# A change to a kernel

A Trainium2 kernel in Tile for eight cores. Each change is traced through the code before it is run; then its result is given, and at the end why.

## The inputs

From the reference program:

~~~python
D_MODEL = 1024
BATCH = 1
SEQ = 1024
DEPTH = 1
FOX_HEADS = 8
FOX_HEAD_DIM = 64
FOX_WIDTH = FOX_HEADS * FOX_HEAD_DIM
Q_BLOCK = 128
GLA_HEADS = 4
GLA_KEY_DIM = 64
GLA_VAL_DIM = 128
GLA_K_WIDTH = GLA_HEADS * GLA_KEY_DIM
GLA_V_WIDTH = GLA_HEADS * GLA_VAL_DIM
GLA_GATE_RANK = 16
GLA_TAU = 16.0
GLA_CHUNK = 64
POOL_WINDOWS = (2, 4, 8, 16)
POOL_GROUPS = len(POOL_WINDOWS)
POOL_GROUP_DIM = 128
POOL_WIDTH = POOL_GROUPS * POOL_GROUP_DIM
N_BRANCHES = 3
RMS_EPS = 1e-6
IN_SPLITS = (FOX_WIDTH, FOX_WIDTH, FOX_WIDTH, FOX_HEADS,
             GLA_K_WIDTH, GLA_K_WIDTH, GLA_V_WIDTH, GLA_GATE_RANK,
             POOL_WIDTH,
             FOX_WIDTH, GLA_V_WIDTH, POOL_WIDTH,
             N_BRANCHES * D_MODEL)
IN_WIDTH = sum(IN_SPLITS)
kernel_name = 'hybrid_fox_gla_pool_gated_block'
_drawn_inputs = setup_float32
def setup_float32(seed: int = 0) -> dict:
    key = jax.random.key(0)
    ks = jax.random.split(key, 18)
    f32 = jnp.float32
    def nrm(k, shape, std):
        return jax.random.normal(k, shape, f32) * std
    return {
        'x': nrm(ks[0], (BATCH, SEQ, D_MODEL), 1.0),
        'c': nrm(ks[1], (BATCH, D_MODEL), 1.0),
        'w_ada': nrm(ks[2], (DEPTH, D_MODEL, 3 * D_MODEL), 0.5 * D_MODEL ** -0.5),
        'b_ada': nrm(ks[3], (DEPTH, 3 * D_MODEL), 0.01),
        'g_pre': 1.0 + nrm(ks[4], (DEPTH, D_MODEL), 0.1),
        'g_post': 1.0 + nrm(ks[5], (DEPTH, D_MODEL), 0.1),
        'w_in': nrm(ks[6], (DEPTH, D_MODEL, IN_WIDTH), D_MODEL ** -0.5),
        'b_forget': 2.0 + nrm(ks[7], (DEPTH, FOX_HEADS), 0.5),
        'w_gla_gate': nrm(ks[8], (DEPTH, GLA_GATE_RANK, GLA_K_WIDTH), GLA_GATE_RANK ** -0.5),
        'b_gla_gate': nrm(ks[9], (DEPTH, GLA_K_WIDTH), 0.1),
        'g_gla_norm': 1.0 + nrm(ks[10], (DEPTH, GLA_V_WIDTH), 0.1),
        'w_pool': nrm(ks[11], (DEPTH, POOL_GROUPS, POOL_GROUP_DIM, POOL_GROUP_DIM), POOL_GROUP_DIM ** -0.5),
        'pool_scale': 1.0 + nrm(ks[12], (DEPTH, POOL_WIDTH), 0.1),
        'w_br_fox': nrm(ks[13], (DEPTH, FOX_WIDTH, D_MODEL), FOX_WIDTH ** -0.5),
        'w_br_gla': nrm(ks[14], (DEPTH, GLA_V_WIDTH, D_MODEL), GLA_V_WIDTH ** -0.5),
        'w_br_pool': nrm(ks[15], (DEPTH, POOL_WIDTH, D_MODEL), POOL_WIDTH ** -0.5),
        'w_out': nrm(ks[16], (DEPTH, D_MODEL, D_MODEL), D_MODEL ** -0.5),
    }
def setup_float32(seed=0):
    import zlib
    import numpy as np
    out = dict(_drawn_inputs(seed))
    spreads = {}
    factors = {'b_ada': 4.411, 'b_gla_gate': 5.77, 'g_gla_norm': 2.82, 'pool_scale': 3.156}
    for name, (base, spread) in spreads.items():
        noise = np.random.default_rng([zlib.crc32(name.encode()), seed]).standard_normal(out[name].shape)
        drawn = base * np.exp(spread * noise) if base else spread * noise
        out[name] = jnp.asarray(drawn.astype(out[name].dtype))
    for name, factor in factors.items():
        out[name] = (out[name] * factor).astype(out[name].dtype)
    return out
def setup_inputs():
    return {k: jnp.asarray(v).astype(jnp.bfloat16) for k, v in setup_float32(0).items()}
~~~

## The kernel

This version passes the check below. Lines that stand in the diff are not repeated here, as marked.

~~~python
import numpy as np
import ml_dtypes
# ... lines 3 to 8 stand in the diff
ALU = mybir.AluOpType
AX = mybir.AxisListType
GROUPS = [list(range(8))]
HEAD = ("core_a", "core_b")
ALLAX = ("core_a", "core_b", "hbm")
O_FQ, O_FK, O_FV, O_FF = 0, 512, 1024, 1536
O_GQ, O_GK, O_GV, O_LR = 1544, 1800, 2056, 2568
O_PU = 2584
O_ZF, O_ZG, O_ZP = 3096, 3608, 4120
O_M = 4632
def input_shard_spec():
    return {
        "w_ada": (None, None, ALLAX),
        "b_ada": (None, ALLAX),
        "b_forget": (None, ALLAX),
        "w_gla_gate": (None, None, HEAD),
        "b_gla_gate": (None, HEAD),
        "g_gla_norm": (None, ALLAX),
        "w_pool": (None, HEAD, None, "hbm"),
        "pool_scale": (None, ALLAX),
    }
def _consts():
    idx = np.arange(128)
    ident = np.eye(128, dtype=np.float32)
    mask_s = np.where(idx[None, :] > idx[:, None], -1e30, 0.0)
    mask_t = mask_s.T
    tri = (idx[:, None] <= idx[None, :]).astype(np.float32)
    ones = np.ones((128, 128), np.float32)
    sel = np.zeros((128, 3, 128), np.float32)
    for k, r in enumerate((5, 6, 7)):
        sel[r, k, :] = 1.0
    cb = np.concatenate([ident, mask_s, mask_t, tri, ones, sel.reshape(128, 384)], axis=1)
    cf = np.concatenate([tri, ones, ident[:, :8]], axis=1)
    bands = np.zeros((4, 128, 2, 144), np.float32)
    for g, w in enumerate((2, 4, 8, 16)):
        tp = idx[:, None]
        t = np.arange(144)[None, :]
        win = ((t - w < tp) & (tp <= t)).astype(np.float32)
        eye = (tp == t).astype(np.float32)
        bands[g, :, 0] = win / np.minimum(t + 1, w) - eye
        bands[g, :, 1] = win / w - eye
    b16 = ml_dtypes.bfloat16
    return cb.astype(b16), cf.astype(np.float32), bands.reshape(4 * 128, 288).astype(b16)
def kernel(tc, ins, outs):
    nc = tc.nc
    out = outs[0]
    x, w_in = ins["x"], ins["w_in"]
    cb_np, cf_np, band_np = _consts()
    cb_d = nc.inline_tensor(cb_np, name="cb_const")
    cf_d = nc.inline_tensor(cf_np, name="cf_const")
    band_d = nc.inline_tensor(band_np, name="band_const")
    pid = nc.partition_id()
    head = pid // 2
# ... lines 62 to 73 stand in the diff
        bada = cp.tile([128, 3], BF, name="bada")
        cb = cp.tile([128, 8 * 128], BF, name="cb")
        ident = cp.tile([128, 128], BF, name="ident")
        cf = cp.tile([128, 264], F32, name="cf")
        band = cp.tile([128, 2, 144], BF, name="band")
        gpre = cp.tile([128, 8], BF, name="gpre")
        bfor = cp.tile([128, 1], BF, name="bfor")
        bgla = cp.tile([128, 1], BF, name="bgla")
        ggla = cp.tile([128, 1], BF, name="ggla")
        pscale = cp.tile([64, 1], BF, name="pscale")
        wgate = cp.tile([128, 128], BF, name="wgate")
        wpool = cp.tile([128, 64], BF, name="wpool")
        ident = ident[:]
        mask_s = cb[:, 128:256]
        mask_t = cb[:, 256:384]
        tri = cb[:, 384:512]
        ones = cb[:, 512:640]
        CT = 464
        CN = 321
        wh = cp.tile([128, 8, CT], BF, name="wh")
        wn = cp.tile([128, 8, CN], BF, name="wn")
        hT = cp.tile([128, 8, 1024], BF, name="hT")
        hT_own = cp.tile([128, 8, 128], BF, name="hT_own")
        nat = cp.tile([128, 8, 384], BF, name="nat")
        wbr = cp.tile([128, 3, 4, 1024], BF, name="wbr")
        oga = [cp.tile([128, 4, 128], BF, name=f"oga{b}") for b in range(3)]
        macc = cp.tile([128, 8, 128], BF, name="macc")
        wmp = st.enter_context(tc.sbuf_pool(name="wmp", bufs=3, reuse_waits="tile"))
        wp = st.enter_context(tc.sbuf_pool(name="work", bufs=1, reuse_waits="tile"))
        def f4(name):
            return wp.tile([128, 1024], F32, name=name, tag="f4", bufs=4)
        def tmp(name):
            return wp.tile([128, 1024], BF, name=name, tag="tmp", bufs=3)
        def big16(name):
            return wmp.tile([128, 8, 1024], BF, name=name, tag="big16")
        xs = big16("xs")
        wada = wp.tile([128, 8, 384], BF, name="wada", tag="ada")
        nc.scalar.preload_act_table_set("natural_log_exp_and_others")
        nc.scalar.dma_start(out=c_col[:], in_=ins["c"][0, :].rearrange("(k p) -> p k", p=128), allow_slow_non_contiguous=True)
        nc.sync.dma_start(out=wada[:], in_=ins["w_ada"][0].rearrange("(k p) c -> p k c", p=128))
        nc.scalar.dma_start(out=ident, in_=cb_d[:, 0:128])
        nc.scalar.dma_start(out=bada[:], in_=ins["b_ada"][0, :].rearrange("(s p) -> p s", p=128), allow_slow_non_contiguous=True)
        def load_x(i):
            nc.sync.dma_start(out=xs[:, i, :], in_=x[0, i * 128:(i + 1) * 128, :])
        def wcols(dst, off, n):
            nc.sync.dma_start(
                out=dst,
                in_=w_in[0, :, bass.ds(off, n)].rearrange("(k p) c -> p k c", p=128),
                allow_slow_non_contiguous=True,
            )
        for i in range(4):
            load_x(i)
        nc.sync.dma_start(out=gpre[:], in_=ins["g_pre"][0, :].rearrange("(k p) -> p k", p=128), allow_slow_non_contiguous=True)
        wcols(wh[:, :, 128:192], O_ZP + pid * 64, 64)
        wcols(wh[:, :, 192:208], O_LR, 16)
        wcols(wn[:, :, 320:321], O_FF + pid, 1)
        wcols(wn[:, :, 256:320], O_FV + pid * 64, 64)
        wcols(wn[:, :, 128:192], O_GV + head * 128 + (64 - half * 64), 64)
        wcols(wn[:, :, 192:256], O_GV + pid * 64, 64)
        wcols(wn[:, :, 0:128], O_PU + head * 128, 128)
        for i in range(4, 8):
            load_x(i)
        nc.sync.dma_start(out=bgla[0:64, :], in_=ins["b_gla_gate"][0, :].unsqueeze(1))
        nc.sync.dma_start(out=bgla[64:128, :], in_=ins["b_gla_gate"][0, :].unsqueeze(1))
        nc.sync.dma_start(out=wgate[64:80, 0:64], in_=ins["w_gla_gate"][0])
        nc.sync.dma_start(out=wgate[64:80, 64:128], in_=ins["w_gla_gate"][0])
        nc.sync.dma_start(out=bfor[:], in_=ins["b_forget"][:, :].to_broadcast([128, 1]))
        wcols(wh[:, :, 208:272], O_FQ + pid * 64, 64)
        wcols(wh[:, :, 272:336], O_FK + pid * 64, 64)
        nc.sync.dma_start(out=cf[:], in_=cf_d[:])
        wcols(wh[:, :, 336:400], O_ZF + pid * 64, 64)
        wcols(wh[:, :, 400:464], O_ZG + pid * 64, 64)
        nc.sync.dma_start(out=cb[:], in_=cb_d[:])
        wcols(wh[:, :, 0:64], O_GQ + head * 64, 64)
        wcols(wh[:, :, 64:128], O_GK + head * 64, 64)
        nc.sync.dma_start(out=band[:], in_=band_d[bass.ds(head * 128, 128), :].rearrange("p (a b) -> p a b", a=2))
        nc.sync.dma_start(out=wpool[:], in_=ins["w_pool"][0, 0])
        nc.sync.dma_start(out=ggla[64:128, :], in_=ins["g_gla_norm"][0, :].unsqueeze(1))
        nc.sync.dma_start(out=pscale[:], in_=ins["pool_scale"][0, :].unsqueeze(1))
        wms = {}
        def load_wm(b):
            wms[b] = big16("wm")
            c0 = O_M + (2, 1, 0)[b] * 1024
            for k in range(0, 8, 4):
                nc.sync.dma_start(out=wms[b][:, k:k + 4, :], in_=w_in[0, k * 128:(k + 4) * 128, c0:c0 + 1024].rearrange("(k p) c -> p k c", p=128))
        def load_wbr(b):
            nc.sync.dma_start(out=wbr[:, b], in_=ins[("w_br_pool", "w_br_gla", "w_br_fox")[b]][0].rearrange("(p j) d -> p j d", j=4))
        for b in range(3):
            load_wm(b)
        for b in range(3):
            load_wbr(b)
        gpost = wp.tile([128, 1024], BF, name="gpost")
        x_own = wp.tile([128, 1024], BF, name="x_own")
        nc.sync.dma_start(out=gpost[:], in_=ins["g_post"][:, :].to_broadcast([128, 1024]))
        nc.sync.dma_start(out=x_own[:], in_=x[0, bass.ds(pid * 128, 128), :])
        e_c = cp.tile([128, 8], F32, name="e_c")
        r_c = cp.tile([128, 8], F32, name="r_c")
        sc = cp.tile([128, 8], BF, name="sc")
        mcol = cp.tile([128, 3], F32, name="mcol")
        modc = cp.tile([128, 8, 3], F32, name="modc")
        acol = cp.tile([128, 8], F32, name="acol")
        ssq = cp.tile([128, 8], F32, name="ssq")
        rstd = cp.tile([128, 8], F32, name="rstd")
        lnt = cp.tile([128, 8], F32, name="lnt")
        eps = cp.tile([128, 1], F32, name="eps")
        nc.gpsimd.memset(eps[:], 1e-6)
        modf = modc[:].rearrange("p r s -> p (r s)")
        ET = mybir.EngineType
        with tc.manual_schedule(engines={ET.Activation, ET.DVE}):
            nc.scalar.activation(e_c[:], c_col[:], ACTF.Exp, scale=-1.0)
            nc.vector.tensor_scalar(e_c[:], e_c[:], 1.0, None, ALU.add)
            nc.vector.reciprocal(r_c[:], e_c[:])
            nc.vector.tensor_tensor(sc[:], r_c[:], c_col[:], ALU.mult)
            pts = {}
            xn = {}
            def sumsq(i, eng):
                junk = f4("junk")
                if eng is nc.scalar:
                    nc.scalar.activation(junk[:], xs[:, i, :], ACTF.Square, accum_out=ssq[:, i:i + 1])
                else:
                    eng.scalar_tensor_tensor(junk[:], xs[:, i, :], 1.0, xs[:, i, :], ALU.mult, ALU.mult, accum_out=ssq[:, i:i + 1])
            def stat(g):
                sl = slice(2 * g, 2 * g + 2)
                nc.scalar.activation(lnt[:, sl], ssq[:, sl], ACTF.Ln, scale=1.0 / 1024, bias=eps[:])
                nc.scalar.activation(rstd[:, sl], lnt[:, sl], ACTF.Exp, scale=-0.5)
            def norm(i, eng):
# ... lines 200 to 214 stand in the diff
                    if k % 4 == 3:
                        nc.scalar.activation(hs, hs, ACTF.Identity, scale=acol[:, k:k + 1], bias=modf[:, k:k + 1])
                    else:
                        nc.vector.tensor_scalar(hs, hs, acol[:, k:k + 1], modf[:, k:k + 1], ALU.mult, ALU.add)
            V, A = nc.vector, nc.scalar
            qa = wp.tile([128, 1024], BF, name="qa")
            ka = wp.tile([128, 1024], BF, name="ka")
            ff = cp.tile([128, 8], F32, name="ff")
            sgn = cp.tile([128, 1], F32, name="sgn")
            zer = cp.tile([128, 8], F32, name="zer")
            lfx = cp.tile([128, 8], F32, name="lfx")
            gsc = cp.tile([128, 1], F32, name="gsc")
            eps4 = cp.tile([128, 1], F32, name="eps4")
            bglaf = cp.tile([128, 1], F32, name="bglaf")
# ... lines 229 to 238 stand in the diff
            with tc.collective(replica_groups=GROUPS, shared_outs=[modc[:]], sems=1) as cc:
                (recv,) = cc.sems
                inc = cc.remote_dma_broadcast_einops(modc[:], mcol[:], remote_sem=recv, repeat="R p f -> S p R f")
                cc.wait_inc(recv, inc, acquire=[modc[:]])
            G = nc.gpsimd
            G.memset(qa[64:96, :], 0.0)
            G.memset(qa[64:66, :], 1.0)
            G.memset(ka[64:96, :], 0.0)
            G.memset(ka[96:97, :], 1.0)
            G.memset(nat[:, :, 320:384], 1.0)
            G.memset(sgn[0:64, :], -1.0 / 16)
# ... lines 250 to 262 stand in the diff
            norm(0, V)
            norm(1, V)
            trans(0)
            trans(1)
            stat(1)
            norm(2, V)
            norm(3, V)
            trans(2)
            trans(3)
            evac(0, V)
            evac(1, A)
            evac(2, V)
# ... lines 275 to 289 stand in the diff
                    col = (q * 4 + e) * 128
# ... lines 291 to 303 stand in the diff
            norm(5, V)
            trans(4)
            trans(5)
            stat(3)
            norm(6, V)
# ... lines 309 to 349 stand in the diff
            nc.tensor.matmul(p_f[:, 0:8], cf[:, 0:128], lf[:], start=True, stop=False)
            nc.tensor.matmul(p_f[:, 0:8], cf[:, 128:256], lfx[:], start=False, stop=True)
# ... lines 352 to 370 stand in the diff
            mid = cum[0:64, :, 63]
            V.tensor_copy(dif[:, 0, 0:1], cum[0:64, 0, 127:128])
            V.tensor_tensor(dif[:, 0, 1:8], cum[0:64, 1:8, 127], cum[0:64, 0:7, 127], ALU.subtract)
# ... lines 374 to 456 stand in the diff
            og_f = wp.tile([64, 1024], BF, name="og_f")
# ... lines 458 to 535 stand in the diff
                        dt = q * 4 + e
# ... lines 537 to 566 stand in the diff
~~~

## The check

Each version is built for the chip and then run in the instruction-level simulator with its race detector on. The run must end, and the outputs must be finite and agree with the reference within bounds. A version can fail by a data race, a semaphore race, a deadlock, NaN or inf, wrong values, a read of memory that it has not written, or a refusal by the build. The simulator fills memory that was never written with NaN and refuses most reads of bytes that still belong to an earlier tile. Tile gives a tile its slot at its first write; tiles of one tag take their slots in the order in which the code first writes them, while other ready work may be reordered; a deadlock over slots is found when the kernel is built.

## Change 1, to the kernel above

~~~diff
--- before.py
+++ after.py
@@ -3,6 +3,8 @@
 from contextlib import ExitStack
 import concourse.bass as bass
 from concourse import mybir
+from concourse.libnrt import get_dma_mask_from_physical
+from concourse.replica_groups import PhysicalAddress, logical_to_physical_core_id
 BF = mybir.dt.bfloat16
 F32 = mybir.dt.float32
 ACTF = mybir.ActivationFunctionType
@@ -62,12 +64,9 @@
     half = pid % 2
     with (
         tc.sbuf_pool(name="const", bufs=1) as cp,
-        tc.psum_pool(name="pbig", bufs=3) as pbig,
-        tc.psum_pool(name="psm", bufs=2) as psm,
+        tc.psum_pool(name="psm", bufs=8) as psm,
         ExitStack() as st,
     ):
-        def big():
-            return pbig.tile([128, 1024], F32, name="big")
         def small():
             return psm.tile([128, 512], F32, name="small")
         c_col = cp.tile([128, 8], BF, name="c_col")
@@ -200,15 +199,15 @@
                 xn[i] = wp.tile([128, 1024], BF, name="xn", tag="xn", bufs=4)
                 eng.tensor_scalar(xn[i][:], xs[:, i, :], rstd[:, i:i + 1], None, ALU.mult)
             def trans(i):
-                pts[i] = psm.tile([128, 8, 128], BF, name="small") if i % 2 and i < 4 else pbig.tile([128, 16, 128], BF, name="big")
+                pts[i] = psm.tile([128, 8, 128], BF, name="small")
                 for k in range(8):
                     nc.tensor.transpose(pts[i][:, k, :], xn[i][:, k * 128:(k + 1) * 128], ident)
             def evac(i, eng):
                 dst = hT[:, :, i * 128:(i + 1) * 128]
                 if eng is nc.scalar:
-                    nc.scalar.copy(dst, pts[i][:, 0:8, :])
+                    nc.scalar.copy(dst, pts[i][:])
                 else:
-                    eng.tensor_copy(dst, pts[i][:, 0:8, :])
+                    eng.tensor_copy(dst, pts[i][:])
             def modulate(h):
                 for k in range(8):
                     hs = hT[:, k, h * 512:(h + 1) * 512]
@@ -229,10 +228,12 @@
             nbgla = cp.tile([128, 1], F32, name="nbgla")
             bforf = cp.tile([128, 1], F32, name="bforf")
             pscf = cp.tile([64, 1], F32, name="pscf")
-            psm_mod = big()
+            psm_mod = small()
             for s in range(3):
                 for k in range(8):
                     nc.tensor.matmul(psm_mod[:, s:s + 1], wada[:, k, s * 128:(s + 1) * 128], sc[:, k:k + 1], start=(k == 0), stop=(k == 7))
+            for k in range(8):
+                nc.tensor.matmul(small()[:, 0:384], wada[:, k, 0:128], wada[:, k, :], start=True, stop=True)
             sumsq(0, A)
             sumsq(1, V)
             nc.vector.tensor_tensor(mcol[:], psm_mod[:, 0:3], bada[:], ALU.add)
@@ -250,13 +251,12 @@
             G.memset(sgn[64:128, :], 1.0 / 16)
             G.memset(zer[:], 0.0)
             G.memset(lfx[:], 0.0)
-            G.memset(gsc[0:64, :], 0.5)
             G.memset(eps4[:], 4e-6)
             G.tensor_copy(bglaf[:], bgla[:])
             G.tensor_scalar(nbgla[:], bgla[:], -1.0, None, ALU.mult)
             G.tensor_copy(bforf[:], bfor[:])
-            G.tensor_scalar(pscf[:], pscale[:], 0.5, None, ALU.mult)
-            G.tensor_scalar(gsc[64:128, :], ggla[64:128, :], 0.5, None, ALU.mult)
+            G.tensor_copy(pscf[:], pscale[:])
+            G.tensor_copy(gsc[64:128, :], ggla[64:128, :])
             stat(0)
             sumsq(2, A)
             sumsq(3, V)
@@ -275,15 +275,20 @@
             evac(3, A)
             nc.vector.scalar_tensor_tensor(acol[:], modf[:, 8:16], 1.0, gpre[:], ALU.add, ALU.mult)
             modulate(0)
-            def proj_h(ps, c0, c1, h):
+            def proj(c0, c1, h):
+                ps = small()
                 for k in range(8):
-                    nc.tensor.matmul(ps[0:c1 - c0, h * 512:(h + 1) * 512], wh[:, k, c0:c1], hT[:, k, h * 512:(h + 1) * 512], start=(k == 0), stop=(k == 7))
+                    nc.tensor.matmul(ps[0:c1 - c0, :], wh[:, k, c0:c1], hT[:, k, h * 512:(h + 1) * 512], start=(k == 0), stop=(k == 7))
+                return ps
             def nat_block(t):
                 ps = small()
                 for k in range(8):
                     nc.tensor.matmul(ps[:, 0:321], hT[:, k, t * 128:(t + 1) * 128], wn[:, k, :], start=(k == 0), stop=(k == 7))
-                V.tensor_copy(ff[:, t:t + 1], ps[:, 320:321])
                 A.copy(nat[:, t, 0:320], ps[:, 0:320])
+                if t < 6:
+                    V.tensor_copy(ff[:, t:t + 1], ps[:, 320:321])
+                else:
+                    A.copy(ff[:, t:t + 1], ps[:, 320:321])
             def filler(b, q):
                 ps = small()
                 for e in range(4):
@@ -291,13 +296,12 @@
                     for k in range(8):
                         nc.tensor.matmul(ps[:, e * 128:(e + 1) * 128], wms[b][:, k, col:col + 128], hT_own[:, k, :], start=(k == 0), stop=(k == 7))
                 V.tensor_copy(tg[:, b, q * 4:(q + 1) * 4, :], ps[:].rearrange("p (a b) -> p a b", a=4))
-            p_zl = big()
             glr = wp.tile([128, 1024], BF, name="glr")
-            proj_h(p_zl, 128, 208, 0)
+            p_zl = proj(128, 208, 0)
             sumsq(4, A)
             sumsq(5, V)
             stat(2)
-            A.copy(glr[0:80, 0:512], p_zl[0:80, 0:512])
+            A.copy(glr[0:80, 0:512], p_zl[0:80, :])
             sumsq(6, A)
             sumsq(7, V)
             norm(4, V)
@@ -309,41 +313,42 @@
             norm(7, V)
             trans(6)
             trans(7)
-            nat_block(0)
             evac(4, V)
             evac(5, A)
-            nat_block(1)
+            nat_block(0)
             evac(6, V)
             evac(7, A)
+            nat_block(1)
             modulate(1)
             nat_block(2)
             nat_block(3)
-            proj_h(p_zl, 128, 208, 1)
-            A.copy(glr[0:80, 512:1024], p_zl[0:80, 512:1024])
-            p_gl = big()
-            for h in range(2):
-                nc.tensor.matmul(p_gl[:, h * 512:(h + 1) * 512], wgate[64:80, :], glr[64:80, h * 512:(h + 1) * 512], start=True, stop=True)
+            p_zl = proj(128, 208, 1)
+            A.copy(glr[0:80, 512:1024], p_zl[0:80, :])
             ga = f4("ga")
             gm = f4("gm")
-            A.activation(ga[:], p_gl[:], ACTF.Abs, bias=bglaf[:])
-            A.activation(gm[:], p_gl[:], ACTF.Relu, scale=-1.0, bias=nbgla[:])
+            for h in range(2):
+                hs = slice(h * 512, (h + 1) * 512)
+                p_gl = small()
+                nc.tensor.matmul(p_gl[:], wgate[64:80, :], glr[64:80, hs], start=True, stop=True)
+                A.activation(ga[:, hs], p_gl[:], ACTF.Abs, bias=bglaf[:])
+                A.activation(gm[:, hs], p_gl[:], ACTF.Relu, scale=-1.0, bias=nbgla[:])
             V.tensor_copy(hT_own[:], hT[:, :, bass.ds(pid * 128, 128)])
             nat_block(4)
             A.activation(ga[:], ga[:], ACTF.Exp, scale=-1.0)
             nat_block(5)
             A.activation(ga[:], ga[:], ACTF.Ln, bias=1.0)
-            nat_block(6)
-            nat_block(7)
             cum = f4("cum")[:].rearrange("p (a b) -> p a b", a=8)
             cumf = cum.rearrange("p a b -> p (a b)")
             V.tensor_tensor_scan(cumf, gm[:], ga[:], 0.0, ALU.add, ALU.add)
+            nat_block(6)
+            nat_block(7)
             fa = cp.tile([128, 8], F32, name="fa")
             fm = cp.tile([128, 8], F32, name="fm")
             lf = cp.tile([128, 8], F32, name="lf")
             A.activation(fa[:], ff[:], ACTF.Abs, bias=bforf[:])
-            V.tensor_scalar(fm[:], ff[:], bforf[:], 0.0, ALU.add, ALU.min)
             A.activation(fa[:], fa[:], ACTF.Exp, scale=-1.0)
             A.activation(fa[:], fa[:], ACTF.Ln, bias=1.0)
+            V.tensor_scalar(fm[:], ff[:], bforf[:], 0.0, ALU.add, ALU.min)
             V.tensor_tensor(lf[:], fm[:], fa[:], ALU.subtract)
             V.tensor_tensor_scan(lfx[:, 1:8], lf[:, 0:7], zer[:, 0:7], 0.0, ALU.add, ALU.add)
             p_f = small()
@@ -352,19 +357,53 @@
             hl = cp.tile([128, 8, 2], BF, name="hl")
             V.tensor_scalar(hl[:, :, 0], p_f[:, 0:8], -1.0, None, ALU.mult)
             V.scalar_tensor_tensor(hl[:, :, 1], p_f[:, 0:8], -1.0, hl[:, :, 0], ALU.mult, ALU.subtract)
-            p_fqk = big()
-            proj_h(p_fqk, 208, 336, 0)
-            proj_h(p_fqk, 208, 336, 1)
-            p_hl = big()
-            for i in range(8):
-                nc.tensor.matmul(p_hl[0:2, i * 128:(i + 1) * 128], hl[:, i, :], ident, start=True, stop=True)
-            A.copy(ka[64:66, :], p_hl[0:2, :])
-            A.mul(qa[0:64, :], p_fqk[0:64, :], 0.125)
-            A.copy(ka[0:64, :], p_fqk[64:128, :])
+            for h in range(2):
+                hs = slice(h * 512, (h + 1) * 512)
+                p_fqk = proj(208, 336, h)
+                A.mul(qa[0:64, hs], p_fqk[0:64, :], 0.125)
+                A.copy(ka[0:64, hs], p_fqk[64:128, :])
+            for h in range(2):
+                p_hl = small()
+                for i in range(4):
+                    nc.tensor.matmul(p_hl[0:2, i * 128:(i + 1) * 128], hl[:, 4 * h + i, :], ident, start=True, stop=True)
+                A.copy(ka[64:66, h * 512:(h + 1) * 512], p_hl[0:2, :])
             rel = f4("rel")[:].rearrange("p (a b) -> p a b", a=8)
             V.tensor_tensor(rel, cum, cum[:, :, 63:64].to_broadcast([128, 8, 128]), ALU.subtract)
             relf = rel.rearrange("p a b -> p (a b)")
+            nm = cp.tile([128, 8], BF, name="nm")
+            nm2 = cp.tile([128, 4, 2], F32, name="nm2")
+            def s_pass(i):
+                w = (i + 1) * 128
+                for hh, h in enumerate(range(0, w, 512)):
+                    ps = small()
+                    e = min(w, h + 512)
+                    diag = e == w
+                    nc.tensor.matmul(ps[:, 0:e - h], qa[0:66, i * 128:(i + 1) * 128], ka[0:66, h:e], start=True, stop=not diag, skip_group_check=True)
+                    if diag:
+                        nc.tensor.matmul(ps[:, w - 128 - h:w - h], ident, mask_s, start=False, stop=True, skip_group_check=True)
+                    dst = nm[:, i:i + 1] if i < 4 else nm2[:, i - 4, hh:hh + 1]
+                    V.tensor_reduce(dst, ps[:, 0:e - h], AX.X, ALU.max, negate=True)
+            def nm_row(h):
+                p_nm = small()
+                for i in range(4):
+                    nc.tensor.matmul(p_nm[0:1, i * 128:(i + 1) * 128], nm[:, 4 * h + i:4 * h + i + 1], ident, start=True, stop=True)
+                A.copy(qa[96:97, h * 512:(h + 1) * 512], p_nm[0:1, :])
+            pT = [wp.tile([128, 1024 - j * 128], BF, name=f"pT{j}") for j in range(8)]
+            def st_pass(j, h):
+                lo = j * 128
+                a, e = max(lo, h * 512), (h + 1) * 512
+                ps = small()
+                diag = a == lo
+                nc.tensor.matmul(ps[:, 0:e - a], ka[0:97, lo:lo + 128], qa[0:97, a:e], start=True, stop=not diag, skip_group_check=True)
+                if diag:
+                    nc.tensor.matmul(ps[:, 0:128], ident, mask_t, start=False, stop=True, skip_group_check=True)
+                A.activation(pT[j][:, a - lo:e - lo], ps[:, 0:e - a], ACTF.Exp)
+            for i in range(4):
+                s_pass(i)
             V.tensor_scalar(relf, relf, -1280.0, 1280.0, ALU.max, ALU.min)
+            A.activation(relf, relf, ACTF.Exp, scale=sgn[:])
+            nm_row(0)
+            p_qk = [proj(0, 128, h) for h in range(2)]
             dif = cp.tile([64, 3, 8], F32, name="dif")
             dec = cp.tile([64, 3, 8], F32, name="dec")
             last = cum[0:64, :, 127]
@@ -374,83 +413,53 @@
             V.tensor_tensor(dif[:, 1, :], last, mid, ALU.subtract)
             V.tensor_copy(dif[:, 2, 0:1], cum[0:64, 0, 63:64])
             V.tensor_tensor(dif[:, 2, 1:8], cum[0:64, 1:8, 63], cum[0:64, 0:7, 127], ALU.subtract)
-            A.activation(relf, relf, ACTF.Exp, scale=sgn[:])
             A.activation(dec[:], dif[:], ACTF.Exp, scale=-1.0 / 16)
-            A.preload_act_table_set("exp_and_others")
-            nm = cp.tile([128, 8], BF, name="nm")
-            def s_pass(i):
-                w = (i + 1) * 128
-                ps = small() if i < 4 else big()
-                for h in range(0, w, 512):
-                    e = min(w, h + 512)
-                    diag = e == w
-                    nc.tensor.matmul(ps[:, h:e], qa[0:66, i * 128:(i + 1) * 128], ka[0:66, h:e], start=True, stop=not diag, skip_group_check=True)
-                    if diag:
-                        nc.tensor.matmul(ps[:, w - 128:w], ident, mask_s, start=False, stop=True, skip_group_check=True)
-                V.tensor_reduce(nm[:, i:i + 1], ps[:, 0:w], AX.X, ALU.max, negate=True)
-            p_z = big()
-            proj_h(p_z, 336, 464, 0)
-            proj_h(p_z, 336, 464, 1)
-            thz = f4("thz")
-            thp = f4("thp")
-            szp = wp.tile([64, 1024], BF, name="szp")
-            sz = wp.tile([128, 1024], BF, name="sz")
-            tg = wp.tile([128, 3, 8, 128], BF, name="tg", tag="ada")
-            for i in range(4):
-                s_pass(i)
-            A.activation(thz[:], p_z[:], ACTF.Tanh, scale=0.5)
-            V.scalar_tensor_tensor(sz[:], thz[:], 1.0, p_z[:], ALU.add, ALU.mult)
-            A.activation(thp[0:64, :], glr[0:64, :], ACTF.Tanh, scale=0.5)
             for i in range(4, 8):
                 s_pass(i)
-            p_qk = big()
-            proj_h(p_qk, 0, 128, 0)
-            proj_h(p_qk, 0, 128, 1)
-            p_nm = big()
-            for i in range(8):
-                nc.tensor.matmul(p_nm[0:1, i * 128:(i + 1) * 128], nm[:, i:i + 1], ident, start=True, stop=True)
-            A.copy(qa[96:97, :], p_nm[0:1, :])
+            V.tensor_tensor(nm[:, 4:8], nm2[:, :, 0], nm2[:, :, 1], ALU.min)
+            for j in range(4):
+                st_pass(j, 0)
+            nm_row(1)
+            tg = wp.tile([128, 3, 8, 128], BF, name="tg", tag="ada")
+            dT = tmp("dT")
+            for h in range(2):
+                p_d = small()
+                for i in range(4 * h, 4 * h + 4):
+                    o = (i % 4) * 128
+                    nc.tensor.matmul(p_d[:, o:o + 128], nat[:, i, 0:128], band[:, min(i, 1), 0:128], start=(o == 0), stop=True, skip_group_check=True)
+                    if i:
+                        nc.tensor.matmul(p_d[:, o:o + 16], nat[:, i - 1, 0:128], band[:, min(i - 1, 1), 128:144], start=False, stop=True, skip_group_check=True)
+                A.copy(dT[:, h * 512:(h + 1) * 512], p_d[:])
             qq = wp.tile([64, 1024], BF, name="qq")
             kk = wp.tile([64, 1024], BF, name="kk")
-            V.scalar_tensor_tensor(qq[:], p_qk[0:64, :], 0.125, relf[0:64, :], ALU.mult, ALU.mult)
-            V.tensor_tensor(kk[:], p_qk[64:128, :], relf[64:128, :], ALU.mult)
-            V.tensor_scalar(sz[:], sz[:], gsc[:], None, ALU.mult)
-            pT = [wp.tile([128, 1024 - j * 128], BF, name=f"pT{j}") for j in range(8)]
-            def st_pass(j):
-                lo = j * 128
-                base = 0 if j < 4 else 512
-                ps = big() if j < 4 else small()
-                first = True
-                for h in range(2):
-                    a, e = max(lo, h * 512), (h + 1) * 512
-                    if a >= e:
-                        continue
-                    nc.tensor.matmul(ps[:, a - base:e - base], ka[0:97, lo:lo + 128], qa[0:97, a:e], start=True, stop=not first, skip_group_check=True)
-                    if first:
-                        nc.tensor.matmul(ps[:, lo - base:lo - base + 128], ident, mask_t, start=False, stop=True, skip_group_check=True)
-                    first = False
-                A.activation(pT[j][:], ps[:, lo - base:1024 - base], ACTF.Exp)
-            filler(0, 0)
+            for h in range(2):
+                hs = slice(h * 512, (h + 1) * 512)
+                V.tensor_tensor(kk[:, hs], p_qk[h][64:128, :], relf[64:128, hs], ALU.mult)
+                V.scalar_tensor_tensor(qq[:, hs], p_qk[h][0:64, :], 0.125, relf[0:64, hs], ALU.mult, ALU.mult)
+            for j in range(8):
+                st_pass(j, 1)
             p_kt = psm.tile([128, 8, 64], BF, name="small")
             for c in range(8):
                 nc.tensor.transpose(p_kt[:, c, :], kk[:, c * 128:(c + 1) * 128], cb[0:64, 0:64])
             kkn = wp.tile([128, 8, 64], BF, name="kkn")
             V.tensor_copy(kkn[:], p_kt[:])
-            for j in range(4):
-                st_pass(j)
-            p_u = big()
-            for c in range(8):
-                nc.tensor.matmul(p_u[0:64, c * 128:(c + 1) * 128], kkn[:, c, :], nat[:, c, 128:256], start=True, stop=True)
             ub = f4("ub")[0:64, :].rearrange("p (a b) -> p a b", a=8)
-            V.tensor_tensor(ub, p_u[0:64, :].rearrange("p (a b) -> p a b", a=8), dec[:, 1, :].unsqueeze(2).to_broadcast([64, 8, 128]), ALU.mult)
-            for j in range(4, 8):
-                st_pass(j)
+            scm = tmp("scm")[:].rearrange("p (a b) -> p a b", a=8)
+            for h in range(2):
+                cs = slice(4 * h, 4 * h + 4)
+                p_u = small()
+                for c in range(4 * h, 4 * h + 4):
+                    nc.tensor.matmul(p_u[0:64, (c % 4) * 128:(c % 4 + 1) * 128], kkn[:, c, :], nat[:, c, 128:256], start=True, stop=True)
+                V.tensor_tensor(ub[:, cs, :], p_u[0:64, :].rearrange("p (a b) -> p a b", a=4), dec[:, 1, cs].unsqueeze(2).to_broadcast([64, 4, 128]), ALU.mult)
+                p_sc = small()
+                for c in range(4 * h, 4 * h + 4):
+                    nc.tensor.matmul(p_sc[:, (c % 4) * 128:(c % 4 + 1) * 128], kk[:, c * 128:(c + 1) * 128], qq[:, c * 128:(c + 1) * 128], start=True, stop=True)
+                V.tensor_tensor(scm[:, cs, :], p_sc[:].rearrange("p (a b) -> p a b", a=4), tri.unsqueeze(1).to_broadcast([128, 4, 128]), ALU.mult)
+            filler(0, 0)
             for c in range(1, 7):
                 V.scalar_tensor_tensor(ub[:, c, :], ub[:, c - 1, :], dec[:, 0, c:c + 1], ub[:, c, :], ALU.mult, ALU.add)
             sb = wp.tile([64, 7, 128], BF, name="sb")
             V.tensor_tensor(sb[:], ub[:, 0:7, :], dec[:, 2, 1:8].unsqueeze(2).to_broadcast([64, 7, 128]), ALU.mult)
-            A.preload_act_table_set("natural_log_exp_and_others")
-            p_pv = big()
             rl = f4("rl")
             rl0 = f4("rl0")[0:64, :]
             ft1 = tmp("ft1")[0:64, :]
@@ -458,78 +467,89 @@
             def pv(h):
                 js = range(4 * h + 4)
                 hs = slice(h * 512, (h + 1) * 512)
+                p_pv = small()
                 for j in js:
                     a, e = max(j * 128, h * 512), (h + 1) * 512
-                    nc.tensor.matmul(p_pv[:, a:e], nat[:, j, 256:384], pT[j][:, a - j * 128:e - j * 128], start=(j == 0), stop=(j == js[-1]), skip_group_check=True)
-                A.activation(rl[64:128, hs], p_pv[64:128, hs], ACTF.Ln)
+                    nc.tensor.matmul(p_pv[:, a - h * 512:], nat[:, j, 256:384], pT[j][:, a - j * 128:e - j * 128], start=(j == 0), stop=(j == js[-1]), skip_group_check=True)
+                A.activation(rl[64:128, hs], p_pv[64:128, :], ACTF.Ln)
                 A.activation(rl0[:, hs], rl[64:128, hs], ACTF.Exp, scale=-1.0)
-                V.tensor_tensor(ft1[:, hs], p_pv[0:64, hs], rl0[:, hs], ALU.mult)
-                V.tensor_tensor(og_f[:, hs], ft1[:, hs], sz[0:64, hs], ALU.mult)
+                V.tensor_tensor(ft1[:, hs], p_pv[0:64, :], rl0[:, hs], ALU.mult)
             def exchange(b, src):
                 with tc.collective(replica_groups=GROUPS, shared_outs=[oga[b][:]], sems=1) as cc:
                     (recv,) = cc.sems
                     inc = cc.remote_dma_broadcast_einops(
                         oga[b][:], src, remote_sem=recv, rearrange="R (p j) (S t) -> S (R p) j t", sizes={"j": 4, "t": 128})
                     cc.wait_inc(recv, inc, acquire=[oga[b][:]])
-            p_sc = big()
-            for c in range(8):
-                nc.tensor.matmul(p_sc[:, c * 128:(c + 1) * 128], kk[:, c * 128:(c + 1) * 128], qq[:, c * 128:(c + 1) * 128], start=True, stop=True)
-            scm = tmp("scm")[:].rearrange("p (a b) -> p a b", a=8)
-            V.tensor_tensor(scm, p_sc[:].rearrange("p (a b) -> p a b", a=8), tri.unsqueeze(1).to_broadcast([128, 8, 128]), ALU.mult)
             pv(0)
+            op_s = tmp("op_s")[0:64, :]
+            for h in range(2):
+                hs = slice(h * 512, (h + 1) * 512)
+                p_o = small()
+                nc.tensor.matmul(p_o[0:64, :], wpool[:], dT[:, hs], start=True, stop=True)
+                A.activation(op_s[:, hs], p_o[0:64, :], ACTF.Identity, scale=pscf[:])
+            osq = tmp("osq")
+            grs = f4("grs")
+            gt1 = tmp("gt1")
+            p_ogs = []
+            for h in range(2):
+                hs = slice(h * 512, (h + 1) * 512)
+                p_og = small()
+                p_ogs.append(p_og)
+                for c in range(4 * h, 4 * h + 4):
+                    o = (c % 4) * 128
+                    nc.tensor.matmul(p_og[:, o:o + 128], nat[:, c, 128:256], scm[:, c, :], start=(o == 0), stop=False, skip_group_check=True)
+                for c in range(max(1, 4 * h), 4 * h + 4):
+                    o = (c % 4) * 128
+                    nc.tensor.matmul(p_og[:, o:o + 128], sb[:, c - 1, :], qq[:, c * 128:(c + 1) * 128], start=False, stop=True, skip_group_check=True)
+                A.activation(osq[:, hs], p_og[:], ACTF.Square)
+            filler(0, 1)
             pv(1)
+            for h in range(2):
+                hs = slice(h * 512, (h + 1) * 512)
+                p_ss = small()
+                nc.tensor.matmul(p_ss[:], ones, osq[:, hs], start=True, stop=True)
+                A.activation(grs[64:128, hs], p_ss[64:128, :], ACTF.Ln, scale=1.0 / 128, bias=eps[64:128, :])
+            A.activation(grs[64:128, :], grs[64:128, :], ACTF.Exp, scale=-0.5)
+            for h in range(2):
+                hs = slice(h * 512, (h + 1) * 512)
+                V.tensor_tensor(gt1[64:128, hs], p_ogs[h][64:128, :], grs[64:128, hs], ALU.mult)
+            szp = wp.tile([64, 1024], BF, name="szp")
+            sz = wp.tile([128, 1024], BF, name="sz")
+            for h in range(2):
+                hs = slice(h * 512, (h + 1) * 512)
+                p_z = proj(336, 464, h)
+                A.activation(sz[:, hs], p_z[:], ACTF.Silu)
+            A.activation(szp[:], glr[0:64, :], ACTF.Silu)
+            og_g = wp.tile([128, 1024], BF, name="og_g")
+            og_p = wp.tile([64, 1024], BF, name="og_p")
+            V.tensor_tensor(og_f[:], ft1, sz[0:64, :], ALU.mult)
             exchange(2, og_f[:])
-            p_og = big()
-            for c in range(8):
-                nc.tensor.matmul(p_og[:, c * 128:(c + 1) * 128], nat[:, c, 128:256], scm[:, c, :], start=(c % 4 == 0), stop=False, skip_group_check=True)
-            for c in range(1, 8):
-                nc.tensor.matmul(p_og[:, c * 128:(c + 1) * 128], sb[:, c - 1, :], qq[:, c * 128:(c + 1) * 128], start=False, stop=True, skip_group_check=True)
-            osq = tmp("osq")
-            A.activation(osq[:], p_og[:], ACTF.Square)
-            p_ss = big()
-            for h in range(2):
-                nc.tensor.matmul(p_ss[:, h * 512:(h + 1) * 512], ones, osq[:, h * 512:(h + 1) * 512], start=True, stop=True)
-            grs = f4("grs")
-            A.activation(grs[64:128, :], p_ss[64:128, :], ACTF.Ln, scale=1.0 / 128, bias=eps[64:128, :])
-            A.activation(grs[64:128, :], grs[64:128, :], ACTF.Exp, scale=-0.5)
-            filler(0, 1)
-            p_d = big()
-            for i in range(8):
-                nc.tensor.matmul(p_d[:, i * 128:(i + 1) * 128], nat[:, i, 0:128], band[:, min(i, 1), 0:128], start=(i % 4 == 0), stop=True, skip_group_check=True)
-                if i:
-                    nc.tensor.matmul(p_d[:, i * 128:i * 128 + 16], nat[:, i - 1, 0:128], band[:, min(i - 1, 1), 128:144], start=False, stop=True, skip_group_check=True)
-            dT = tmp("dT")
-            A.copy(dT[:], p_d[:])
-            gt1 = tmp("gt1")
-            og_g = wp.tile([128, 1024], BF, name="og_g")
-            V.tensor_tensor(gt1[64:128, :], p_og[64:128, :], grs[64:128, :], ALU.mult)
+            V.tensor_scalar(sz[64:128, :], sz[64:128, :], gsc[64:128, :], None, ALU.mult)
             V.tensor_tensor(og_g[64:128, :], gt1[64:128, :], sz[64:128, :], ALU.mult)
             exchange(1, og_g[64:128, :])
-            p_o = big()
-            for h in range(2):
-                nc.tensor.matmul(p_o[0:64, h * 512:(h + 1) * 512], wpool[:], dT[:, h * 512:(h + 1) * 512], start=True, stop=True)
-            og_p = wp.tile([64, 1024], BF, name="og_p")
-            V.scalar_tensor_tensor(szp[:], thp[0:64, :], 1.0, glr[0:64, :], ALU.add, ALU.mult)
-            V.scalar_tensor_tensor(og_p[:], p_o[0:64, :], pscf[:], szp[:], ALU.mult, ALU.mult)
+            V.tensor_tensor(og_p[:], op_s, szp[:], ALU.mult)
             exchange(0, og_p[:])
+            A.activation(tg[:, 0], tg[:, 0], ACTF.Tanh, scale=0.5)
             filler(1, 0)
             filler(1, 1)
+            A.activation(tg[:, 1], tg[:, 1], ACTF.Tanh, scale=0.5)
             filler(2, 0)
             filler(2, 1)
+            A.activation(tg[:, 2], tg[:, 2], ACTF.Tanh, scale=0.5)
             wout = big16("wout")
             nc.sync.dma_start(out=wout[:], in_=ins["w_out"][0].rearrange("(k p) d -> p k d", p=128))
-            for b in (2, 1, 0):
-                A.activation(tg[:, b], tg[:, b], ACTF.Tanh, scale=0.5)
             A.preload_act_table_set("natural_log_exp_and_others")
             gcol = cp.tile([128, 8], BF, name="gcol")
-            V.tensor_copy(gcol[:], modf[:, 16:24])
-            pg = big()
-            for k in range(8):
-                nc.tensor.matmul(pg[:, k * 128:(k + 1) * 128], gcol[:, k:k + 1].to_broadcast([128, 128]), ident, start=True, stop=True)
+            nc.gpsimd.tensor_copy(gcol[:], modf[:, 16:24])
             gg = f4("gg")
-            V.tensor_tensor(gg[:], pg[:], gpost[:], ALU.mult)
+            for h in range(2):
+                hs = slice(h * 512, (h + 1) * 512)
+                pg = small()
+                for k in range(4):
+                    nc.tensor.matmul(pg[:, k * 128:(k + 1) * 128], gcol[:, 4 * h + k:4 * h + k + 1].to_broadcast([128, 128]), ident, start=True, stop=True)
+                V.tensor_tensor(gg[:, hs], pg[:], gpost[:, hs], ALU.mult)
             ytmp = tmp("ytmp")[:].rearrange("p (a b) -> p a b", a=8)
-            for b in (2, 1, 0):
+            for b in range(3):
                 for q in range(2):
                     ps = small()
                     for e in range(4):
@@ -537,30 +557,48 @@
                         for j in range(4):
                             nc.tensor.matmul(ps[:, e * 128:(e + 1) * 128], wbr[:, b, j, dt * 128:(dt + 1) * 128], oga[b][:, j, :], start=(j == 0), stop=(j == 3))
                     sl = slice(q * 4, q * 4 + 4)
-                    dst = macc if b == 2 else ytmp
+                    dst = macc if b == 0 else ytmp
                     V.scalar_tensor_tensor(dst[:, sl, :], tg[:, b, sl, :], 1.0, ps[:].rearrange("p (a b) -> p a b", a=4), ALU.add, ALU.mult)
-                    if b != 2:
+                    if b:
                         V.tensor_tensor(macc[:, sl, :], ytmp[:, sl, :], macc[:, sl, :], ALU.add)
             mT = macc
-            p_out = big()
             oss = cp.tile([128, 2], F32, name="oss")
             os1 = cp.tile([128, 1], F32, name="os1")
             ors = cp.tile([128, 1], F32, name="ors")
             junk2 = wp.tile([128, 512], BF, name="junk2")
-            fin = wp.tile([128, 1024], BF, name="fin")
             ft = f4("ft")
-            for h in range(2):
-                for k in range(8):
-                    nc.tensor.matmul(p_out[:, h * 512:(h + 1) * 512], mT[:, k, :], wout[:, k, h * 512:(h + 1) * 512], start=(k == 0), stop=(k == 7))
-                A.activation(junk2[:], p_out[:, h * 512:(h + 1) * 512], ACTF.Square, accum_out=oss[:, h:h + 1])
-                V.tensor_tensor(ft[:, h * 512:(h + 1) * 512], p_out[:, h * 512:(h + 1) * 512], gg[:, h * 512:(h + 1) * 512], ALU.mult)
+            p_out = [small(), small()]
+            for kq in range(2):
+                for h in range(2):
+                    for k in range(4 * kq, 4 * kq + 4):
+                        nc.tensor.matmul(p_out[h][:], mT[:, k, :], wout[:, k, h * 512:(h + 1) * 512], start=(k == 0), stop=(k == 7))
+            for h in range(2):
+                A.activation(junk2[:], p_out[h][:], ACTF.Square, accum_out=oss[:, h:h + 1])
+                V.tensor_tensor(ft[:, h * 512:(h + 1) * 512], p_out[h][:], gg[:, h * 512:(h + 1) * 512], ALU.mult)
             V.tensor_tensor(os1[:], oss[:, 0:1], oss[:, 1:2], ALU.add)
             A.activation(ors[:], os1[:], ACTF.Ln, scale=1.0 / 1024, bias=eps4[:])
             A.activation(ors[:], ors[:], ACTF.Exp, scale=-0.5)
-            V.scalar_tensor_tensor(fin[:], ft[:], ors[:], x_own[:], ALU.mult, ALU.add)
+            fins = [wp.tile([128, 512], BF, name=f"fin{h}") for h in range(2)]
+            for h in range(2):
+                hs = slice(h * 512, (h + 1) * 512)
+                V.scalar_tensor_tensor(fins[h][:], ft[:, hs], ors[:], x_own[:, hs], ALU.mult, ALU.add)
             every = big16("every")
-            with tc.collective(replica_groups=GROUPS, shared_outs=[every[:]], sems=1) as cc:
-                (recv,) = cc.sems
-                inc = cc.remote_dma_broadcast_einops(every[:], fin[:], remote_sem=recv, repeat="R p f -> S p R f")
-                cc.wait_inc(recv, inc, acquire=[every[:]])
-            nc.sync.dma_start(out=out[0].rearrange("(r p) d -> p r d", p=128), in_=every[:])
+            with tc.collective(replica_groups=GROUPS, shared_outs=[every[:]], sems=2) as cc:
+                recv = cc.sems
+                for arm in tc.SwitchCoreId([ET.Pool], n=128):
+                    rank = arm.logical % 8
+                    base = arm.logical - rank
+                    to = PhysicalAddress.from_phys(logical_to_physical_core_id(base, arm.node_id_4), node_id=arm.node_id_4)
+                    mask = get_dma_mask_from_physical(arm.pa.phys, to.phys)
+                    for h in range(2):
+                        cc.remote_dma(every[:, rank, h * 512:(h + 1) * 512], fins[h][:], remote_sem=recv[h], pid=to.pnc, routing_id=to.rid, dma_engine_mask=mask)
+                    if rank == 0:
+                        total = 0
+                        for r in range(8):
+                            src = logical_to_physical_core_id(base + r, arm.node_id_4)
+                            total += bin(get_dma_mask_from_physical(src, to.phys)).count("1")
+                        for h in range(2):
+                            cc.wait_inc(recv[h], total, acquire=[every[:, :, h * 512:(h + 1) * 512]])
+            for h in range(2):
+                hs = slice(h * 512, (h + 1) * 512)
+                nc.sync.dma_start(out=out[0, :, hs].rearrange("(r p) d -> p r d", p=128), in_=every[:, :, hs])
~~~

### Trace

1. Hunks in order.
 - Imports: DMA-mask and core-address helpers.
 - Pools: `pbig` (3×2 banks) and `psm` (2) become one `psm` of 8 one-bank slots, tag `small`.
 - `trans`/`evac`: `[128, 8, 128]` BF tiles, 2048 B each.
 - Setup: eight unread warm-up matmuls; `gsc`, `pscf` lose the factor 0.5.
 - Projections: `proj` returns one bank per half; `ff` columns 6 and 7 are written by ACT.
 - Attention: `s_pass`, `nm_row`, `st_pass` by halves, new `nm2`.
 - GLA and pool: split by halves, new `op_s`, Silu replaces the tanh form.
 - Merge: branch order 0, 1, 2; `p_out` is two banks.
 - End: `fins`, two semaphores, sends to rank 0 in place of the broadcast, output DMA in two halves.

2. PSUM capacity. 8 × 2048 B = 16 KiB, the whole partition. `psm_mod` plus eight warm-ups is nine tiles. The ninth follows the release of a warm-up that has no reader, so no reader is owed. Its operands, `wada[:, k, 0:128]` and 384 moving columns, were loaded by the `wada` DMA, and 384 fp32 fit a bank.

3. Can long-lived tiles stall the eight slots? `p_qk` holds two from before `s_pass(4)` until `kk` and `qq`. The tiles between (reduces, exps, `p_nm`, `p_d`) are consumed on ACT or DVE earlier in code order, through the other six. `p_ogs` holds two across `filler(0, 1)`, `pv(1)` and two `p_ss`; these need only earlier work and have six slots. No consumer sits behind a producer needing its slot.

4. The `tmp` tag has three slots, written first as `dT`, `scm`, `ft1`, `op_s`, `osq`, `gt1`, `ytmp`. `op_s` for h=0 needs a slot while `dT` is still read by the h=1 matmul. Is that a cycle? That matmul writes another `small()` and does not read `op_s`, so PE can go on, and `dT` is released. `osq` h=0 likewise waits for `scm`, whose last readers are the `p_og` matmuls of h=1; they read `nat`, `scm`, `sb`, `qq`, none written by ACT after `osq`. `gt1` takes `osq`'s slot after both `p_ss` matmuls. `ytmp` follows `og_f`, which releases `ft1`. No cycle forms.

5. The `f4` tag has four slots. `ga`, `gm`, `cum`, `rel` fill them. `tensor_tensor_scan(cumf, gm[:], ga[:], ...)` frees two; `ub` and `rl` take these. `dif` and `rel` end `cum`, and the `kk`/`qq` loop ends `rel`; `rl0` and `grs` follow. `gg` comes after `rl0` and `rl` have had their last reads. This ordering is sound.

6. `s_pass` numbers. i=0: w=128, one matmul on columns 0:128, diagonal mask on 0:128. i=3: w=512, mask on 384:512. i=4: h=0 has e=512, not diagonal; h=512 has e=640, mask on columns 0:128. i=7: mask on 384:512. Each half writes its `nm2` entry, so all 4×2 entries exist before `nm[:, 4:8]`. With `negate=True`, the minimum of two negated maxima is the negated maximum.

7. `st_pass(j, h)`: j=3, h=0 gives a=384, e=512, written to `pT[3][:, 0:128]`; j=3, h=1 gives a=512, columns 128:640; j=7 gives a=896, 128 columns. `pv(1)`, j=0 covers all 512 columns with start, and j=7 ends with columns 384:512. `nm_row(0)` precedes h=0 passes and `nm_row(1)` precedes h=1, so each `qa[96:97]` half is written before it is read.

8. Accumulation. `p_d` and `p_og` set start only at o=0. The Trainium skill's PSUM page says that such a matmul clears the bits of its whole bank and that a later one without it overwrites where bits are clear. Each half is its own bank, and only the first matmul in it starts; later blocks overwrite, then accumulate. `p_out[h]` starts at k=0 in its own bank and adds k=4..7 on the second trip. No bits are lost.

9. Gate algebra. The old form was 0.5·z·(1+tanh(z/2)), which is Silu(z). With the 0.5 removed from `gsc` and `pscf`, values match. `gsc[0:64]` is now unwritten; its only read is `gsc[64:128, :]`. `op_s` uses `pscf`, written by `G.tensor_copy`. `szp` reads `glr[0:64]`, both halves copied earlier. `macc` starts at b=0, matching `if b:`.

10. `ff[:, 6:8]` from ACT are written before `fa` on the same engine, and DVE's `fm` follows with a tracked dependency. Two engines reading one `nat_block` bank are serialised by Tile's bank tracking.

11. The final exchange. For every arm, `to` is built from `base = arm.logical - rank`, so all eight cores send to rank 0. Rank r sends `every[:, r, 0:512]` and `every[:, r, 512:1024]`, with one semaphore per half. On rank 0 the slices r=0..7 cover all of `every`, and `total` sums the mask bits of all eight sources, each with the mask its sender used. Separate semaphores keep one half's increments from filling the other's count.

12. What fills `every` on ranks 1 to 7? The removed `remote_dma_broadcast_einops` wrote all ranks' buffers and was followed by an unconditional wait. Now no sender targets ranks 1..7, and `cc.wait_inc` with its `acquire` stands under `if rank == 0:`. Is the output DMA also guarded? `nc.sync.dma_start(out=out[0, :, hs]..., in_=every[:, :, hs])` is outside both the switch and the `if`, so each core issues it.

13. Which bytes would rank 1 read? `big16` has three slots for `xs`, three `wm`, `wout`, `every`. The sixth tile takes a slot that an earlier weight tile held. On rank 1 those bytes contain that tile's data and no instruction writes them as `every`. That is the stale read the simulator is stated to refuse. Even with the refusal aside, `out` on those cores would hold weights. The printed lines do not show whether outputs of ranks 1..7 are compared.

14. Weighing. The slot and arithmetic suspicions close, and no earlier failure was found. The read of `every` on seven cores is certain on every schedule and comes at the last DMA. The forecast is a refused stale read there. Doubt remains because rank 0, taken alone, is complete and consistent, and the treatment of the other cores' reads is not visible.

Verdict before the run: it reads memory that it has not written, or goes out of bounds (chance of passing: 42 in 100).

### Result

The version read memory that it had not written, or went out of bounds.

~~~text
concourse.bass_interp.WorkerFailure: Worker process crashed during simulation: 3 (exit code 1), 4 (exit code 1), 5 (exit code 1), 8 (exit code 1)
Worker 3 raised RuntimeError: Attempt to read data for sbuf tensor every_1281 (id: 126) accessed memory that's potentially conflicting with
- wm_179 (line 107, id: 32)
(The other workers' errors are in this exception's `raised`, and on stderr.)
~~~

## Trying a fix

Steps 12 and 13 found this fault. Worker 3 reads `every_1281` (id 126) in the output DMA, over bytes still belonging to `wm_179` (id 32): no send targets its buffer. Every destination has to become a receiver, because each core still issues that DMA and was served before.

~~~diff
--- before.py
+++ after.py
@@ -589,15 +589,14 @@
                     rank = arm.logical % 8
                     base = arm.logical - rank
-                    to = PhysicalAddress.from_phys(logical_to_physical_core_id(base, arm.node_id_4), node_id=arm.node_id_4)
-                    mask = get_dma_mask_from_physical(arm.pa.phys, to.phys)
+                    total = 0
+                    for r in range(8):
+                        peer = logical_to_physical_core_id(base + r, arm.node_id_4)
+                        to = PhysicalAddress.from_phys(peer, node_id=arm.node_id_4)
+                        mask = get_dma_mask_from_physical(arm.pa.phys, to.phys)
+                        for h in range(2):
+                            cc.remote_dma(every[:, rank, h * 512:(h + 1) * 512], fins[h][:], remote_sem=recv[h], pid=to.pnc, routing_id=to.rid, dma_engine_mask=mask)
+                        total += bin(get_dma_mask_from_physical(peer, arm.pa.phys)).count("1")
                     for h in range(2):
-                        cc.remote_dma(every[:, rank, h * 512:(h + 1) * 512], fins[h][:], remote_sem=recv[h], pid=to.pnc, routing_id=to.rid, dma_engine_mask=mask)
-                    if rank == 0:
-                        total = 0
-                        for r in range(8):
-                            src = logical_to_physical_core_id(base + r, arm.node_id_4)
-                            total += bin(get_dma_mask_from_physical(src, to.phys)).count("1")
-                        for h in range(2):
-                            cc.wait_inc(recv[h], total, acquire=[every[:, :, h * 512:(h + 1) * 512]])
+                        cc.wait_inc(recv[h], total, acquire=[every[:, :, h * 512:(h + 1) * 512]])
             for h in range(2):
                 hs = slice(h * 512, (h + 1) * 512)
~~~

Each core now receives eight row blocks for both halves, and each arm announces the mask bits of its own eight sources, so both output reads wait for written bytes. PSUM and SBUF totals stay as they are. The risks are the sixteen sends per arm, masks for pairs not used before, and a fault that the early stop hid. None of these shows in the printed lines, so passing is somewhat likelier than not. Chance of passing: 62 in 100.

The patched version passed the check.

The pass confirms the cause: with every core a receiver, both output reads find written bytes. The patch cures the fault but gives up the gather to rank 0 alone, sending each half to eight cores. "Every destination has to become a receiver" is too strong: confining the output DMA to rank 0 would also end the unwritten read, though whether the other cores' outputs are compared is not printed. The patched version was not run on a chip.

## Why change 1 failed

A read after the join waits for the largest announced count, but no wait puts data on a core that receives none. Before the change the broadcast pushed to all eight ranks, so an output DMA on each core was sound.

Refusing bytes of an earlier tile is the check's rule. A chip would store leftover bytes to `out` from ranks 1 to 7 (not run).

The trace in hindsight. The forecast was right. Steps 12 and 13 decided it: no sender targets ranks 1 to 7, while the output DMA "is outside both the switch and the `if`". The slot count of step 13 holds.

Step 14 is false where it says the read "comes at the last DMA": the loop issues two output DMAs, one per half, and the first (h=0) already reads unwritten `every`.

The doubt in step 14, how reads on the other cores are treated, is settled: four workers raised errors. Whether outputs of ranks 1 to 7 are compared stays open, because the patched version fills `every` on all eight cores. The trace named no second fault, and the pass shows none.

To carry over. When a broadcast is replaced by sends to one core, list every later read of the destination buffer and check that each core issuing such a read also receives the data; otherwise confine the read to the receiver or send to the other cores as well.
